# A change to a kernel

A Trainium2 kernel in raw Bass. Each change is traced through the code before it is run; then its result is given, and at the end why.

## The inputs

From the reference program:

~~~python
D_MODEL = 1024
BATCH = 1
SEQ = 512
DEPTH = 2
GRID_W = 64
CTX_LEN = 256
HEAD_DIM = 64
NA_HEADS = 4
NA_WIN_R = 8
NA_WIN_C = 16
NA_QCB = 16
NA_BAND = 32
FNET_GROUPS = 4
FNET_GROUP_DIM = 64
SWA_HEADS = 4
SWA_KV_HEADS = 2
SWA_WINDOW = 128
SWA_BLOCK = 128
HGRN_HEADS = 4
HGRN_DK = 64
HGRN_DV = 64
HGRN_CHUNK = 64
ROPE_THETA = 10000.0
EPS = 1e-6
W_A = NA_HEADS * HEAD_DIM
W_B = FNET_GROUPS * FNET_GROUP_DIM
W_C = SWA_HEADS * HEAD_DIM
W_C_KV = SWA_KV_HEADS * HEAD_DIM
W_DK = HGRN_HEADS * HGRN_DK
W_DV = HGRN_HEADS * HGRN_DV
D_MIX = W_A + W_B + W_C + W_DV
IN_SPLITS = (W_A, W_A, W_A, W_B, W_C, W_C_KV, W_C_KV, W_DK, W_DK, W_DK, W_DV, W_DV)
D_IN = sum(IN_SPLITS)
D_FF = -(-8 * D_MODEL // (3 * 256)) * 256
kernel_name = "hybrid_natten_fnet_swa_hgrn2_dit"
F32 = jnp.float32
_drawn_inputs = setup_inputs
def setup_inputs(seed: int = 0) -> dict:
    key = jax.random.key(seed)
    ks = jax.random.split(key, 20)
    nrm = lambda k, shape, s: jax.random.normal(k, shape, F32) * s
    return {
        'x': nrm(ks[0], (BATCH, SEQ, D_MODEL), 1.0),
        'c': nrm(ks[1], (BATCH, D_MODEL), 1.0),
        'ctx': nrm(ks[2], (BATCH, CTX_LEN, D_MODEL), 1.0),
        'c_ctx': nrm(ks[3], (D_MODEL,), 1.0),
        'w_ada': nrm(ks[4], (DEPTH, D_MODEL, 6 * D_MODEL), 0.5 * D_MODEL ** -0.5),
        'b_ada': nrm(ks[5], (DEPTH, 6 * D_MODEL), 0.02),
        'g_pre_mix': 1.0 + nrm(ks[6], (DEPTH, D_MODEL), 0.1),
        'g_post_mix': 1.0 + nrm(ks[7], (DEPTH, D_MODEL), 0.1),
        'g_pre_ffn': 1.0 + nrm(ks[8], (DEPTH, D_MODEL), 0.1),
        'g_post_ffn': 1.0 + nrm(ks[9], (DEPTH, D_MODEL), 0.1),
        'w_in': nrm(ks[10], (DEPTH, D_MODEL, D_IN), D_MODEL ** -0.5),
        'w_out': nrm(ks[11], (DEPTH, D_MIX, D_MODEL), D_MIX ** -0.5),
        'na_rpb': nrm(ks[12], (DEPTH, NA_HEADS, 2 * NA_WIN_R - 1, 2 * NA_WIN_C - 1), 0.2),
        'w_fnet': nrm(ks[13], (DEPTH, W_B, W_B), W_B ** -0.5),
        'swa_sink': nrm(ks[14], (DEPTH, SWA_HEADS), 1.0),
        'hgrn_lb_logits': nrm(ks[15], (2, DEPTH, W_DK), 1.0),
        'hgrn_norm_g': 1.0 + nrm(ks[16], (DEPTH, W_DV), 0.1),
        'w_ffn_in': nrm(ks[17], (DEPTH, D_MODEL, 2 * D_FF), D_MODEL ** -0.5),
        'w_ffn_out': nrm(ks[18], (DEPTH, D_FF, D_MODEL), D_FF ** -0.5),
    }
def setup_inputs(seed=0):
    import zlib
    import numpy as np
    out = dict(_drawn_inputs(seed))
    spreads = {}
    factors = {'na_rpb': 8.0, 'swa_sink': 8.0, 'hgrn_lb_logits': 3.341}
    for name, (base, spread) in spreads.items():
        noise = np.random.default_rng([zlib.crc32(name.encode()), seed]).standard_normal(out[name].shape)
        drawn = base * np.exp(spread * noise) if base else spread * noise
        out[name] = __import__('jax').numpy.asarray(drawn.astype(out[name].dtype))
    for name, factor in factors.items():
        out[name] = (out[name] * factor).astype(out[name].dtype)
    return out
~~~

## The kernel

This version passes the check below. Parts that the changes do not touch are left out, as marked.

~~~python
from contextlib import ExitStack
import numpy as np
import concourse.bass as bass
from concourse import mybir
from concourse.alu_op_type import AluOpType as ALU
ACT = mybir.ActivationFunctionType
AX_X = mybir.AxisListType.X
F32 = mybir.dt.float32
F32R = mybir.dt.float32r
U8 = mybir.dt.uint8
P = 128
D = 1024
NC = D // P
LAT, CTX = 512, 256
TOK = LAT + CTX
DEPTH = 2
DFF = 2816
GRID_W, ROWS = 64, LAT // 64
HD = 64
EPS = 1e-6
NEG = -1e30
SCALE = HD ** -0.5
KA, VA, KS, VS, FF, FB, IV, QA, UB, QS, QD, GD = 0, 2, 4, 5, 6, 8, 10, 12, 14, 16, 18, 20
N_PROJ, N_PROJ_CTX = 22, 12
FFN_CHUNKS = (8, 8, 6)
RING = 3
# ... lines 27 to 31 left out
RPB_W = 64
RPB_PAD = 16
BAND = 32
BAND0 = (0, 8, 24, 32)
LEVELS = 7
KEYS = 640
# ... lines 38 to 41 left out
    at = {"proj": g}
# ... lines 43 to 54 left out
def backwards(ap):
    dims = [list(d) for d in ap.ap]
    step, n = dims[-1]
    return bass.AP(ap.tensor, ap.offset + step * (n - 1), dims[:-1] + [[-step, n]])
# ... lines 59 to 64 left out
def attention_plan(kind, layer):
    return [(True, t) for t in range(4)] + ([(False, t) for t in range(2)] if layer < DEPTH - 1 else [])
def hybrid_kernel(nc, xT, cvec, wstream, adaT, badaT, gT, rpb, wf, sink, lbT, hgT, dftL, dftC, dftD, rotm,
                  rope, swamask, namask, lvmask, sqc, out):
    with ExitStack() as ctx:
        def sem(name):
            return ctx.enter_context(nc.semaphore(name))
# ... lines 72 to 76 left out
        def at(name, shape, dt, base, off=0):
            return nc.alloc_sbuf_tensor_at(name, shape, dt, offset=base + off)
        CH = TOK * 4
        r_x, r_h, r_big, r_f = region(NC * CH), region(2 * NC * CH), region(N_PROJ * CH), region(NC * CH)
# ... lines 81 to 86 left out
        u_t = at("u_t", [P, N_PROJ, TOK], F32, r_big)
# ... lines 88 to 93 left out
        f_t = at("f_t", [P, NC, TOK], F32, r_f)
# ... lines 95 to 101 left out
        def small(name, shape, dt=F32):
            n = int(np.prod(shape[1:])) * (4 if dt == F32 else 1)
            small_top[0] += (n + 31) // 32 * 32
            assert small_top[0] <= 5700
            return at(name, shape, dt, r_sm, small_top[0] - (n + 31) // 32 * 32)
        consts = small("consts", [P, 3, P])
        ones, ident, blockones = consts[:, 0], consts[:, 1], consts[:, 2]
# ... lines 109 to 116 left out
        eps_c = small("eps_c", [P, 1])
        sinks = small("sinks", [P, DEPTH, 4])
        sink8 = small("sink8", [P, DEPTH, 4])
        lbc = small("lbc", [P, 2, DEPTH, 2])
        lb = small("lb", [P, 2, 2])
# ... lines 122 to 154 stand in the diff
        hkt = [at(f"hkt{p}", [P, 2, TOK], F32, *a) for p, a in enumerate(((r_h, 36864), (r_big, (UB - 1) * CH)))]
        hd = [at(f"hd{p}", [P, 2, TOK // 2], F32, r_h, 43008 + 3072 * p) for p in range(2)]
        hms = at("hms", [P, TOK], F32, r_h, 43008)
        hs = [at(f"hs{p}", [P, TOK], F32, r_f, (6 + p) * CH) for p in range(2)]
        hq = [at(f"hq{p}", [P, 2, TOK], F32, r_big, 2 * p * CH) for p in range(2)]
        hv = [at(f"hv{p}", [P, 6, P], F32, r_big, (KS + p) * CH) for p in range(2)]
        ho = [at(f"ho{p}", [P, TOK], F32, r_big, b * CH) for p, b in enumerate((UB + 1, QA))]
        hst = [at(f"hst{p}", [P, 2, 6, P], F32, *a) for p, a in enumerate(((r_big, QS * CH), (r_h, 6144)))]
# ... lines 163 to 171 stand in the diff
        bank_free = [sem(f"block_bank_free{u}") for u in range(2)]
        hid_hi_done, hid_lo_done = sem("hid_hi_done"), sem("hid_lo_done")
        ada_ld = [sem(f"ada_loaded{u}") for u in range(2)]
        ada_done, ada_copied = sem("ada_products_done"), sem("ada_copied")
        x_ld = [sem(f"x_loaded{k}") for k in range(2)]
        s_in, s_cin, s_cb = sem("inputs_loaded"), sem("c_loaded"), sem("c_activated")
        s_out = sem("output_stored")
        consts_done = sem("small_consts_done")
        dve_chain, act_chain, pool_chain = sem("dve_chain"), sem("act_chain"), sem("pool_chain")
        sq_sum = sem("squares_summed")
        ada_0_ld = [sem(f"ada_first_loaded{k}") for k in range(ADA_FIRST)]
        ada_0_done = sem("ada_first_done")
        sq_ready, sq_used = sem("squares_ready"), sem("squares_used")
        rstd_ready = sem("rstd_ready")
        scaled = sem("scaled_ready")
        hhi_ready, hlo_ready = sem("h_hi_ready"), sem("h_lo_ready")
        x_upd, pn_m = sem("x_updated"), sem("post_norm_scaled")
        mix_done = sem("mixer_done")
        fn_ld, fn_a, fn_abe = sem("fnet_loaded"), sem("fnet_channels"), sem("fnet_channels_copied")
        fn_t, fn_te, fn_o = sem("fnet_tokens"), sem("fnet_tokens_copied"), sem("fnet_out")
        at_ld, rope_ld = sem("swa_masks_loaded"), sem("rope_tables_loaded")
# ... lines 193 to 202 stand in the diff
        hg_ld, hg_gate, hg_mc = sem("hgrn_masks_loaded"), sem("hgrn_gates"), sem("hgrn_masks_converted")
        hg_f = sem("hgrn_gates_bounded")
        def by_pair(name):
            return [sem(f"{name}{p}") for p in range(2)]
# ... lines 207 to 215 left out
        TP = [tile_counts(l) for l in range(DEPTH)]
        full = [l < DEPTH - 1 for l in range(DEPTH)]
        width = [TOK if f else LAT for f in full]
        MIXERS = 4
        phases = [(kind, l) for l in range(DEPTH) for kind in ("na", "swa")]
        unit0, tile0 = {}, {}
        nu = nt = 0
# ... lines 223 to 229 stand in the diff
            return ha[p][:, 0, off:off + 1], TOK
        def facing(rows, m, blocks):
            step, n = rows.ap[1]
            return bass.AP(rows.tensor, rows.offset, [list(rows.ap[0]), [step + m, 2], [2 * m, blocks], [1, m]])
        def decay_across(p, i, off, blocks, back):
            a, rows = totals(p, i, off)
# ... lines 236 to 239 left out
        LEVEL_AT = [0, 0] + [TOK - (TOK >> i) for i in range(1, LEVELS)]
# ... lines 241 to 243 left out
        def _(sp):
            for v in range(2):
                sp.dma_start(c_b[:, v], bass.AP(cvec.tensor, v * D, [[0, P], [1, D]])).then_inc(s_cin, 16)
# ... lines 247 to 287 left out
        def _(pool):
# ... lines 289 to 294 left out
            def link(ins):
                chain[0] += 1
                ins.then_inc(pool_chain, 1)
                pool.wait_ge(pool_chain, chain[0])
# ... lines 299 to 309 left out
            for k in range(2):
                half = xT.rearrange("(k c p) t -> k p c t", k=2, p=P)[k]
                pool.dma_start(x[:, NC // 2 * k:NC // 2 * (k + 1)], half).then_inc(x_ld[k], 16)
            pool.dma_start(bada[:], badaT).then_inc(s_in, 16)
            pool.dma_start(gcol[:], gT).then_inc(s_in, 16)
            pool.dma_start(sinks[:], bass.AP(sink.tensor, 0, [[0, P], [4, DEPTH], [1, 4]])).then_inc(s_in, 16)
# ... lines 316 to 319 left out
            for l in range(DEPTH):
# ... lines 321 to 323 left out
                    pool.wait_ge(ada_0_done, 4 * ADA_FIRST)
                pool.dma_start(fn_d[:], dftD).then_inc(fn_ld, 16)
                pool.dma_start(fn_l[:], dftL).then_inc(fn_ld, 16)
                pool.dma_start(fn_c[:], dftC).then_inc(fn_ld, 16)
# ... lines 328 to 365 stand in the diff
                    for i in range(N_OUT // 2):
                        ada_loads(12 + i, 1)
                        squares(tp["wout"], 2 * i, 2, T)
# ... lines 369 to 373 left out
        def _(act):
            chain = [0]
            def link(ins):
                chain[0] += 1
                ins.then_inc(act_chain, 1)
                act.wait_ge(act_chain, chain[0])
# ... lines 380 to 414 left out
            def inverse_root(T):
                act.wait_ge(sq_used, nsq[0])
                link(act.activation(lnms[:, 0:T], ps[2][:, 0:T], ACT.Ln, bias=eps_c[:, 0:1], scale=1.0 / D))
                act.activation(rstd[:, 0:T], lnms[:, 0:T], ACT.Exp, scale=-0.5).then_inc(rstd_ready, 1)
            def late_mean_square(T):
                act.activation(lnms[:, 0:T], f_t[:, NC - 1, 0:T], ACT.Square).then_inc(sq_ready, 1)
                nsq[0] += 1
                inverse_root(T)
            def pre_norm(T, ready):
                mean_square(x, T, ready)
                for c in range(NC):
                    for lo, hi, v in STREAMS[:2 if T == TOK else 1]:
                        act.wait_ge(scaled, nn[0] + 1)
                        nn[0] += 1
                        act.activation(h_hi[:, c, lo:hi], tmp[:, c % 2, lo:hi], ACT.Identity,
                                       bias=col_sh[:, c, v:v + 1]).then_inc(hhi_ready, 1)
# ... lines 431 to 460 stand in the diff
            act.activation(c_b[:].rearrange("p v d -> p (v d)"), c_b[:].rearrange("p v d -> p (v d)"),
                           ACT.Silu).then_inc(s_cb, 1)
            for u in range(2):
                act.wait_ge(raw_ld[u], 16)
                act.activation(w_hi[:, u].rearrange("p c n -> p (c n)"), raw[:, u], ACT.Copy).then_inc(w_hi_done, 1)
            for l in range(DEPTH):
                tp, T = TP[l], width[l]
                if l == 0:
# ... lines 469 to 472 left out
                    act.activation(lbt[:], lbt[:], ACT.Exp).then_inc(consts_done, 1)
# ... lines 474 to 548 left out
        def _(pe):
# ... lines 550 to 590 left out
            def fourier(l):
# ... lines 592 to 594 left out
                for j in range(T // P):
                    if j >= 2:
                        pe.wait_ge(fn_abe, done + j - 1)
                    for b in range(2):
                        mm = pe.matmul(ps[j % 2][:, 256 * b:256 * b + 256], u_t[:, UB + b, P * j:P * j + P],
# ... lines 600 to 602 left out
                for b in range(2):
                    for lo, hi, m, tab in ((0, LAT, 4, fn_l), (LAT, TOK, 2, fn_c))[:2 if T == TOK else 1]:
                        for j in range(m):
                            for part in range(2):
                                mm = pe.matmul(ps[b][:, lo:hi],
                                               fn_ab[:, lo // P + j, 256 * b + P * part:256 * b + P * part + P],
                                               tab[:, j, part], start=j + part == 0, stop=j == m - 1 and part == 1)
                    mm.then_inc(fn_t, 1)
                pe.wait_ge(fn_te, 2 * (l + 1))
                for n in range(2):
                    for lo, hi, _ in STREAMS[:2 if T == TOK else 1]:
                        for b in range(2):
                            mm = pe.matmul(ps[2 + n][:, lo:hi], fn_w[:, b, P * n:P * n + P], fn_f[:, b, lo:hi],
                                           start=b == 0, stop=b == 1)
                    mm.then_inc(fn_o, 1)
# ... lines 618 to 693 stand in the diff
                    for j in range(6):
                        mm = pe.transpose(ps[2][:, P * j:P * j + P], u_t[:, VS, P * j:P * j + P], ident)
                    mm.then_inc(at_pre, 1)
                    pe.wait_ge(rope_ld, 32 * (l + 1))
                    for n, blk in enumerate((KS, QS, QS + 1)):
                        if n >= 2:
                            pe.wait_ge(rope_d, 3 * l + n - 1)
# ... lines 701 to 711 stand in the diff
                        transposes(s - 2)
                    if s >= 3:
                        pv(s - 3)
            def level_products(p, i, T):
                m = 1 << i
                bank = ps[2 * p + i % 2]
                for c in range(T // P):
                    for g in range(2):
                        k0 = P * c + 64 * g
                        for j in range(2):
                            r = slice(64 * j, 64 * j + 64)
                            dst = bank[64 * g:64 * g + 64, 512 * j + 64 * c:512 * j + 64 * c + 64]
                            if i == LEVELS - 1:
                                q = hq[p][r, 1 - g, P * c + 64 - 64 * g:P * c + 128 - 64 * g]
                            else:
                                q = hq[p][r, 0, k0:k0 + 64]
                                q = bass.AP(q.tensor, q.offset, [list(q.ap[0]), [2 * m, 32 // m], [TOK + m, 2], [1, m]])
                                dst = dst.rearrange("p (n two m) -> p n two m", two=2, m=m)
                            mm = pe.matmul(dst, hs[p][r, k0:k0 + 64], q, start=True, stop=True)
                return mm
            def hgrn(l):
                T = width[l]
                pe.wait_ge(mix_done, MIXERS * l + 3)
                for p in range(2):
                    for c in range(6):
                        mm = pe.transpose(ps[2 * p][:, P * c:P * c + P], u_t[:, IV + p, P * c:P * c + P], ident)
# ... lines 738 to 828 left out
        def _(dve):
            chain = [0]
            def link(ins):
                chain[0] += 1
                ins.then_inc(dve_chain, 1)
                dve.wait_ge(dve_chain, chain[0])
# ... lines 835 to 908 left out
            def post_norm(l, gt, g, T):
# ... lines 910 to 914 left out
                for c in range(NC + 1):
                    if c < NC:
                        for lo, hi, v in st:
                            dve.scalar_tensor_tensor(f_t[:, c, lo:hi], f_t[:, c, lo:hi], col_gg[:, c, v:v + 1],
                                                     rstd[:, lo:hi], ALU.mult, ALU.mult).then_inc(pn_m, 1)
                    if c:
                        dve.wait_ge(pn_m, nm[0] + c * len(st))
                        dve.tensor_tensor(x[:, c - 1, 0:T], x[:, c - 1, 0:T], f_t[:, c - 1, 0:T], ALU.add)\
                           .then_inc(x_upd, 1)
                nm[0] += NC * len(st)
                nx[0] += NC
                dve.wait_ge(x_upd, nx[0])
# ... lines 927 to 938 stand in the diff
                        m = na_m[:, cb].unsqueeze(1).to_broadcast([P, ROWS, BAND])
                        r = na_r[:, cb % 2].rearrange("p (r h c) -> p r h c", r=ROWS, h=4)[:, :, h]
                        ins = dve.scalar_tensor_tensor(v, r, 1.0 / SCALE, m, ALU.mult, ALU.add)
# ... lines 942 to 984 stand in the diff
                        src = src.rearrange("p (b r c) -> p b r c", r=ROWS, c=16)
                    else:
                        o = P * i if lat else LAT + P * i
                        dst = dst[:, :, o:o + P]
                        src = src.rearrange("p (b t) -> p b t", b=2)
                    dve.tensor_copy(dst, src).then_inc(at_o, 1)
                if kind == "na":
# ... lines 992 to 1029 stand in the diff
                T = width[l]
                nch = T // P
                dve.wait_ge(mix_done, MIXERS * l + 3)
                dve.wait_ge(hg_ld, 16 * (l + 1))
# ... lines 1034 to 1042 left out
                for p in range(2):
# ... lines 1044 to 1050 left out
                    for d in range(2):
                        ins = dve.tensor_tensor(hq[p][:, 1 - d, 0:T], u_t[:, QD + p, 0:T],
# ... lines 1053 to 1097 left out
                for d in (1, 0):
                    for p in range(2):
                        dve.wait_ge(hg_ds[p], 2 * l + 2 - d)
                        for j, c in enumerate(ORDER[d][:5]):
# ... lines 1102 to 1104 left out
                            else:
                                at0 = chunk_decay + c
# ... lines 1107 to 1109 left out
                for p in range(2):
                    dve.wait_ge(hg_rs[p], l + 1)
                    link(dve.scalar_tensor_tensor(hatt[p][:, 0, 0:T], ps[2 * p][:, 0:T], hgain[:, l, p:p + 1],
                                                  hkt[p][:, 1, 0:T], ALU.mult, ALU.mult))
# ... lines 1114 to 1120 stand in the diff
                ins.then_inc(consts_done, 1)
                dve.wait_ge(consts_done, 3)
                link(dve.tensor_tensor(lb1[:], lbt[:, 0], lbt[:, 1], ALU.add))
                link(dve.reciprocal(lb1[:], lb1[:]))
# ... lines 1125 to 1185 left out
ORDER = ((4, 5, 0, 1, 2, 3), (5, 4, 3, 2, 1, 0))
# ... lines 1187 to 1191 left out
    tiles = []
    swa = np.r_[0:64, 128:192, 64:128, 192:256] + 8 * P
# ... lines 1194 to 1216 left out
    first = d % 32 < 16
# ... lines 1218 to 1222 left out
    swa = np.zeros((P, 3, 640), f)
    for kind in range(3):
        rel = np.arange(384) - P * kind - d[:, None]
        swa[:, kind, :384] = np.where(np.abs(rel) <= 128, 0, NEG)
    na = np.zeros((P, 4, BAND), f)
    for cb in range(4):
# ... lines 1229 to 1269 left out
~~~

## The check

Each version is built for the chip and then run in the instruction-level simulator with its race detector on. The run must end, and the outputs must be finite and agree with the reference within bounds. A version can fail by a data race, a semaphore race, a deadlock, NaN or inf, wrong values, a read of memory that it has not written, or a refusal by the build. The simulator fills memory that was never written with NaN and refuses most reads of bytes that still belong to an earlier tile. The race detector takes semaphore waits and drains, with what follows from them, as order. Queue order serves between TensorE's matmuls and transposes, except in the row-tile case below; on another engine it does not order a compute instruction's write after an earlier compute instruction's read, whatever the distance. It also counts as data races, when nothing orders them, two engines on one PSUM bank and 32-partition quadrant, reads included; two matmuls from different row tiles of one tiling mode into one bank and quadrant; and two Pool instructions in which different Q7 cores both read or both write the same 16 partitions, the cores being counted from each operand's start partition. A wait on an engine's compute instruction covers its earlier compute instructions. Most reads of SBUF or PSUM bytes last written under another tensor's name are refused, padding included.

## Change 1, to the kernel above

~~~diff
--- before.py
+++ after.py
@@ -122,33 +122,30 @@
         lb1 = small("lb1", [P, 2, 2])
         lbt = small("lbt", [P, 2, 2, 2])
         hgain = small("hgain", [P, DEPTH, 2])
-        mx = small("mx", [P, 2])
-        nb = small("nb", [P, 4])
-        sums = small("sums", [P, 4])
-        rinv = small("rinv", [P, 1])
+        mx = small("mx", [P, 2, 2])
+        nb = small("nb", [P, 3, 2])
+        sums = small("sums", [P, 3, 2])
+        rinv = small("rinv", [P, 3, 2])
         fn_l = at("fn_l", [P, 4, 2, LAT], F32, r_f)
         fn_c = at("fn_c", [P, 2, 2, CTX], F32, r_f, 16384)
         fn_d = at("fn_d", [P, 2 * P], F32, r_f, 20480)
         fn_w = at("fn_w", [P, 2, 2 * P], F32, r_f, 21504)
         fn_ab = at("fn_ab", [P, 6, 4 * P], F32, r_h)
         fn_f = at("fn_f", [P, 2, TOK], F32, r_h, 12288)
-        s_sb = at("s_sb", [P, 4, 656], F32, r_h)
-        p_sb = at("p_sb", [P, 3, 656], F32, r_h, 10496)
-        pt_sb = at("pt_sb", [P, 2, 640], F32, r_h, 18368)
-        na_b = at("na_b", [P, 9, 256], F32, r_h, 23488)
-        na_v = at("na_v", [P, 2, 2, 256], F32, r_h, 32704)
-        na_vc = at("na_vc", [P, 2, 256], F32, r_h, 36800)
-        na_m = at("na_m", [P, 4, BAND], F32, r_h, 38848)
-        na_r = at("na_r", [P, 2, 1024], F32, r_h, 39360)
-        na_q = at("na_q", [P, 2, 2, 2, P], F32, r_f, 4 * CH)
-        na_qc = at("na_qc", [P, 2, 2, CTX], F32, r_f, 4 * CH + 4096)
-        na_vs = at("na_vs", [P, 2, 2, 256], F32, r_f, 6 * CH + 2048)
-        qz = at("qz", [P, 2, 2, TOK], F32, r_big)
-        sw_m = at("sw_m", [P, 3, 640], F32, r_h, 23488)
-        sw_v = at("sw_v", [P, 6, P], F32, r_h, 31168)
+        s_sb = at("s_sb", [P, 3, 2, 656], F32, r_h)
+        pt_sb = at("pt_sb", [P, 2, 2 * KEYS], F32, r_h, 15744)
+        na_b = at("na_b", [P, 9, 256], F32, r_h, 25984)
+        na_v = at("na_v", [P, 2, 2, 256], F32, r_h, 35200)
+        na_m = at("na_m", [P, 4, BAND], F32, r_h, 39296)
+        na_r = at("na_r", [P, 2, 1024], F32, r_h, 39808)
+        na_q = at("na_q", [P, 2, 2, P], F32, r_f, 4 * CH)
+        na_vs = at("na_vs", [P, 2, 2, 256], F32, r_f, 4 * CH + 2048)
+        na_vc = at("na_vc", [P, 2, 256], F32, r_f, 6 * CH)
+        sw_m = at("sw_m", [P, 3, 640], F32, r_h, 25984)
+        sw_v = at("sw_v", [P, 6, P], F32, r_h, 33664)
+        sw_t = at("sw_t", [P, 2, LAT], F32, r_h, 36736)
         sw_cs = at("sw_cs", [P, 2, LAT], F32, r_big, 16 * CH - 4608)
         sw_r = at("sw_r", [P, P], F32, r_big, 16 * CH - 512)
-        sw_t = at("sw_t", [P, 2, LAT], F32, r_h, 38848)
         hk = [at(f"hk{p}", [P, 2, TOK], F32, r_h, 6144 * p) for p in range(2)]
         ha = [at(f"ha{p}", [P, 2, TOK], F32, r_h, 12288 + 6144 * p) for p in range(2)]
         hatt = [at(f"hatt{p}", [P, 2, TOK], F32, r_h, 24576 + 6144 * p) for p in range(2)]
@@ -163,9 +160,11 @@
         hmask = at("hmask", [P, LEVELS - 1, HD], U8, r_big, QS * CH)
         ident64 = at("ident64", [P, HD], F32, r_big, QS * CH + 6 * P * 4)
         hmask_f = at("hmask_f", [P, 2 * LEVELS, P], F32, r_big, QA * CH)
-        ps = [ctx.enter_context(nc.psum_tensor(f"ps{i}", [P, 1024], F32)) for i in range(4)]
-        ps_out = [ps[3][:, 0:512], ps[3][:, 512:1024]]
-        ps_v = ps[2][:, 512:1024]
+        psum = ctx.enter_context(nc.psum_tensor("psum", [P, 4096], F32))
+        ps = [psum[:, 1024 * i:1024 * i + 1024] for i in range(4)]
+        pt_ps = psum[:, 2048:2048 + 2 * KEYS]
+        ps_v = psum[:, 3072:3584].rearrange("p (j d) -> p j d", j=2)
+        ps_out = psum[:, 3584:3840]
         raw_ld = [sem(f"raw_loaded{u}") for u in range(RING)]
         w_hi_done, w_lo_done = sem("w_hi_done"), sem("w_lo_done")
         blk_done = sem("block_product_done")
@@ -193,10 +192,10 @@
         na_ld = [sem(f"na_bias_loaded{u}") for u in range(2)]
         na_mask = sem("na_mask_loaded")
         na_bias, na_st = sem("na_bias_ready"), sem("na_block_staged")
-        sw_st = sem("swa_queries_staged")
         at_pre, at_pre_c = sem("attention_v_transposed"), sem("attention_v_copied")
         rope_p, rope_d = sem("rope_rotated"), sem("rope_done")
-        at_s, at_n, at_p = sem("scores"), sem("score_max"), sem("probs")
+        at_s, at_m, at_n, at_p = sem("scores"), sem("score_max"), sem("score_max_negated"), sem("probs")
+        at_r, at_k = sem("prob_sums_inverted"), sem("sink_column_restored")
         at_t, at_tc, at_pv = sem("probs_transposed"), sem("probs_t_copied"), sem("pv_done")
         at_q, at_o = sem("probs_scaled"), sem("attention_out_copied")
         nv_t, nv_c = sem("na_v_transposed"), sem("na_v_copied")
@@ -223,7 +222,21 @@
         for ph in phases:
             unit0[ph], tile0[ph] = nu, nt
             tiles = attention_plan(*ph)
-            nu, nt = nu + 4 * len(tiles), nt + len(tiles)
+            nu, nt = nu + 2 * len(tiles), nt + len(tiles)
+        def heads(kind, r):
+            if kind == "na":
+                return [(2 * r + j, QA + r, r, j) for j in range(2)]
+            return [(2 * j + (r ^ j), QS + (r ^ j), j, r ^ j) for j in range(2)]
+        def local_keys(kind):
+            return 384 if kind == "swa" else 256
+        def key_count(kind, tile):
+            return local_keys(kind) * tile[0] + CTX
+        def score_columns(kind, s, tile):
+            if kind == "na":
+                return [1024 * (s % 2) + 512 * j + 256 - 256 * tile[0] for j in range(2)]
+            if tile[0]:
+                return [1024 * j + 128 for j in range(2)]
+            return [1024 * j + 512 * (s % 2) for j in range(2)]
         def totals(p, i, off):
             if i == 0:
                 return u_t[:, FF + p, 0:1], 2 * TOK
@@ -328,38 +341,38 @@
                 pool.dma_start(fn_w[:], wf[l]).then_inc(fn_ld, 16)
                 if l == 0:
                     ada_loads(1, 11)
-                pool.wait_ge(mix_done, MIXERS * l + 1)
-                for z in (na_q[64:128, :, :, 0], na_q[0:64, :, :, 1], na_qc[64:128, :, 0], na_qc[0:64, :, 1]):
-                    ins = pool.memset(z, 0.0)
-                ins.then_inc(na_st, 1)
-                for cb in range(4):
+                def stage(cb):
                     if cb >= 2:
-                        pool.wait_ge(at_s, unit0["na", l] + 4 * (cb - 1))
-                    pool.wait_ge(na_st, 5 * l + cb + 1)
-                    for p in range(2):
-                        v = u_t[:, VA + p, 0:LAT].rearrange("p (r c) -> p r c", c=GRID_W)
-                        ins = pool.tensor_copy(na_vs[:, cb % 2, p].rearrange("p (r c) -> p r c", c=BAND),
+                        pool.wait_ge(at_s, unit0["na", l] + 2 * (cb - 1))
+                    for r in range(2):
+                        v = u_t[:, VA + r, 0:LAT].rearrange("p (r c) -> p r c", c=GRID_W)
+                        ins = pool.tensor_copy(na_vs[:, cb % 2, r].rearrange("p (r c) -> p r c", c=BAND),
                                                v[:, :, BAND0[cb]:BAND0[cb] + BAND])
                     link(ins)
-                    for p in range(2):
-                        q = u_t[:, QA + p, 0:LAT].rearrange("p (r c) -> p r c", c=GRID_W)
-                        for h in range(2):
-                            a = slice(64 * h, 64 * h + 64)
-                            ins = pool.tensor_copy(na_q[a, cb % 2, p, h].rearrange("p (r c) -> p r c", c=16),
-                                                   backwards(q[a, :, 16 * cb:16 * cb + 16]))
-                    if full[l] and cb == 3:
-                        for h in range(2):
-                            a = slice(64 * h, 64 * h + 64)
-                            ins = pool.tensor_copy(na_qc[a, :, h], u_t[a, QA:QA + 2, LAT:TOK])
+                    for r in range(2):
+                        q = u_t[:, QA + r, 0:LAT].rearrange("p (r c) -> p r c", c=GRID_W)
+                        ins = pool.tensor_copy(na_q[:, cb % 2, r].rearrange("p (r c) -> p r c", c=16),
+                                               backwards(q[:, :, 16 * cb:16 * cb + 16]))
                     ins.then_inc(na_st, 1)
-                pool.wait_ge(mix_done, MIXERS * l + 2)
-                pool.memset(qz[64:128, :, 0], 0.0)
-                ins = pool.memset(qz[0:64, :, 1], 0.0)
-                if full[l]:
-                    for h in range(2):
-                        a = slice(64 * h, 64 * h + 64)
-                        ins = pool.tensor_copy(qz[a, :, h, LAT:TOK], u_t[a, QS:QS + 2, LAT:TOK])
-                ins.then_inc(sw_st, 1)
+                def normalise(kind, s):
+                    tile, u = attention_plan(kind, l)[s // 2], unit0[kind, l] + s
+                    n = key_count(kind, tile)
+                    pool.wait_ge(at_r, u + 1)
+                    if kind == "swa":
+                        a = (s + 1) % 2
+                        pool.tensor_copy(s_sb[:, s % 3, :, KEYS], sink8[:, l, a:4 - a:3 - 2 * a]).then_inc(at_k, 1)
+                    for j in range(2):
+                        p = s_sb[:, s % 3, j, KEYS - n:KEYS]
+                        pool.tensor_scalar(p, p, rinv[:, s % 3, j:j + 1], None, ALU.mult).then_inc(at_q, 1)
+                pool.wait_ge(mix_done, MIXERS * l + 1)
+                stage(0)
+                stage(1)
+                for s in range(2 * len(attention_plan("na", l))):
+                    normalise("na", s)
+                    if s % 2 == 1 and s // 2 < 2:
+                        stage(s // 2 + 2)
+                for s in range(2 * len(attention_plan("swa", l))):
+                    normalise("swa", s)
                 pool.wait_ge(mix_done, MIXERS * l + 4)
                 tp, T = TP[l], width[l]
                 if l == 0:
@@ -431,30 +444,27 @@
             def attention(kind, l):
                 tiles = attention_plan(kind, l)
                 u0 = unit0[kind, l]
-                U = 4 * len(tiles)
-                if kind == "swa":
-                    act.wait_ge(mix_done, MIXERS * l + 2)
-                else:
-                    act.wait_ge(mix_done, MIXERS * l + 1)
+                U = 2 * len(tiles)
+                k0 = sum(2 * len(attention_plan("swa", m)) for m in range(l))
+                act.wait_ge(mix_done, MIXERS * l + (1 if kind == "na" else 2))
                 for s in range(U + 2):
                     if s >= 2:
                         v = s - 2
-                        n = (384 if kind == "swa" else 256) * tiles[v // 4][0] + 256
+                        n = key_count(kind, tiles[v // 2])
                         act.wait_ge(at_t, u0 + v + 1)
                         if u0 + v >= 2:
                             act.wait_ge(at_pv, u0 + v - 1)
-                        act.activation(pt_sb[:, v % 2, 0:n], ps[2][:, 0:n], ACT.Copy).then_inc(at_tc, 1)
+                        act.activation(pt_sb[:, v % 2, 0:2 * n], pt_ps[:, 0:2 * n], ACT.Copy).then_inc(at_tc, 1)
                     if s < U:
-                        n = (384 if kind == "swa" else 256) * tiles[s // 4][0] + 256
+                        n = key_count(kind, tiles[s // 2])
                         last = KEYS + (kind == "swa")
                         act.wait_ge(at_n, u0 + s + 1)
-                        if u0 + s >= 3:
-                            act.wait_ge(at_t, u0 + s - 2)
-                        if u0 + s >= 4:
-                            act.wait_ge(at_q, u0 + s - 3)
-                        act.activation(p_sb[:, s % 3, KEYS - n:last], s_sb[:, s % 4, KEYS - n:last], ACT.Exp,
-                                       bias=nb[:, s % 4:s % 4 + 1], scale=SCALE,
-                                       accum_out=sums[:, s % 4:s % 4 + 1]).then_inc(at_p, 1)
+                        if kind == "swa" and s >= 3:
+                            act.wait_ge(at_k, k0 + s - 2)
+                        for j in range(2):
+                            p = s_sb[:, s % 3, j, KEYS - n:last]
+                            act.activation(p, p, ACT.Exp, bias=nb[:, s % 3, j:j + 1], scale=SCALE,
+                                           accum_out=sums[:, s % 3, j:j + 1]).then_inc(at_p, 1)
             for u in range(2):
                 act.sem_inc(bank_free[u], 1)
             act.wait_ge(s_cin, 32)
@@ -618,76 +628,77 @@
             def attention(kind, l):
                 tiles = attention_plan(kind, l)
                 u0, t0 = unit0[kind, l], tile0[kind, l]
-                U = 4 * len(tiles)
-                L = 384 if kind == "swa" else 256
-                def queries(t, h):
-                    lat, i = tiles[t]
-                    if kind == "na":
-                        return na_q[:, i % 2, h // 2, h % 2] if lat else na_qc[:, h // 2, h % 2, P * i:P * i + P]
-                    o = P * i if lat else LAT + P * i
-                    return qz[:, h % 2, h // 2, o:o + P]
+                U = 2 * len(tiles)
+                L = local_keys(kind)
                 def scores(s):
-                    t, h = s // 4, s % 4
-                    lat, i = tiles[t]
-                    bank = ps[s % 2]
-                    if u0 + s >= 2:
-                        pe.wait_ge(at_n, u0 + s - 1)
-                    kb = KA + h // 2 if kind == "na" else KS
-                    if lat:
-                        if kind == "na":
-                            keys = u_t[:, kb, 0:LAT].rearrange("p (r c) -> p r c", c=GRID_W)
-                            keys = keys[:, :, BAND0[i]:BAND0[i] + BAND]
-                            dst = bank[:, 256:512].rearrange("p (r c) -> p r c", c=BAND)
-                        else:
-                            first = P * min(max(i - 1, 0), 1)
-                            keys = u_t[:, kb, first:first + L]
-                            dst = bank[:, 512 - L:512]
-                        pe.matmul(dst, queries(t, h), keys, start=True, stop=True)
-                    pe.matmul(bank[:, 512:768], queries(t, h), u_t[:, kb, LAT:TOK],
-                              start=True, stop=True).then_inc(at_s, 1)
+                    lat, i = tiles[s // 2]
+                    same_columns_before = s - 1 if kind == "swa" and (lat or tiles[(s - 1) // 2][0]) else s - 2
+                    if same_columns_before >= 0:
+                        pe.wait_ge(at_m, 2 * (u0 + same_columns_before) + 2)
+                    at0 = score_columns(kind, s, tiles[s // 2])
+                    pair = heads(kind, s % 2)
+                    for local in range(lat, -1, -1):
+                        for j, (h, blk, _, _) in enumerate(pair):
+                            rows = slice(64 * j, 64 * j + 64)
+                            kb = KA + s % 2 if kind == "na" else KS
+                            q = u_t[rows, blk, P * i:P * i + P] if lat else u_t[rows, blk, LAT + P * i:LAT + P * i + P]
+                            if kind == "na" and lat:
+                                q = na_q[rows, i % 2, s % 2]
+                            if not local:
+                                at1 = at0[j] + L * lat
+                                dst, keys = psum[:, at1:at1 + CTX], u_t[rows, kb, LAT:TOK]
+                            elif kind == "na":
+                                dst = psum[:, at0[j]:at0[j] + L].rearrange("p (r c) -> p r c", c=BAND)
+                                keys = u_t[rows, kb, 0:LAT].rearrange("p (r c) -> p r c", c=GRID_W)
+                                keys = keys[:, :, BAND0[i]:BAND0[i] + BAND]
+                            else:
+                                first = P * min(max(i - 1, 0), 1)
+                                dst, keys = psum[:, at0[j]:at0[j] + L], u_t[rows, kb, first:first + L]
+                            mm = pe.matmul(dst, q, keys, start=True, stop=True)
+                    mm.then_inc(at_s, 1)
                 def transposes(v):
-                    n = L * tiles[v // 4][0] + 256
-                    pe.wait_ge(at_q, u0 + v + 1)
+                    n = key_count(kind, tiles[v // 2])
                     if u0 + v >= 1:
                         pe.wait_ge(at_tc, u0 + v)
-                    for j in range(n // P):
-                        o = KEYS - n + P * j
-                        mm = pe.transpose(ps[2][:, P * j:P * j + P], p_sb[:, v % 3, o:o + P], ident)
+                    for j in range(2):
+                        pe.wait_ge(at_q, 2 * (u0 + v) + j + 1)
+                        for c in range(n // P):
+                            o = KEYS - n + P * c
+                            mm = pe.transpose(pt_ps[:, n * j + P * c:n * j + P * c + P], s_sb[:, v % 3, j, o:o + P], ident)
                     mm.then_inc(at_t, 1)
                 def pv(v):
-                    t, h = v // 4, v % 4
+                    t, r = v // 2, v % 2
                     lat, i = tiles[t]
-                    n = L * lat + 256
+                    n = key_count(kind, tiles[t])
                     pe.wait_ge(at_tc, u0 + v + 1)
-                    if h == 0 and t0 + t >= 2:
-                        pe.wait_ge(at_o, t0 + t - 1)
-                    if kind == "na" and h == 0:
+                    if r == 0 and t:
+                        pe.wait_ge(at_o, t0 + t)
+                    if kind == "na" and r == 0:
                         pe.wait_ge(nv_c, 5 * l + (i + 2 if lat else 1))
-                    a = 64 * (h % 2)
-                    dst = ps_out[(t0 + t) % 2][a:a + 64, P * (h // 2):P * (h // 2) + P]
-                    for j in range(n // P):
-                        local = j < L // P and lat
-                        if kind == "na":
-                            val = (na_v[:, i % 2, j] if local else na_vc[:, j - L // P * lat])[:, HD * h:HD * h + HD]
-                        else:
-                            row = min(max(i - 1, 0), 1) + j if local else 4 + j - L // P * lat
-                            val = sw_v[:, row, HD * (h // 2):HD * (h // 2) + HD]
-                        mm = pe.matmul(dst, val, pt_sb[:, v % 2, P * j:P * j + P], start=j == 0,
-                                       stop=j == n // P - 1, skip_group_check=True)
+                    for c in range(n // P):
+                        local = c < L // P and lat
+                        for j, (h, _, blk, half) in enumerate(heads(kind, r)):
+                            dst = ps_out[64 * half:64 * half + 64, P * blk:P * blk + P]
+                            if kind == "na":
+                                val = (na_v[:, i % 2, c] if local else na_vc[:, c - L // P * lat])[:, HD * h:HD * h + HD]
+                            else:
+                                row = min(max(i - 1, 0), 1) + c if local else 4 + c - L // P * lat
+                                val = sw_v[:, row, HD * j:HD * j + HD]
+                            mm = pe.matmul(dst, val, pt_sb[:, v % 2, n * j + P * c:n * j + P * c + P], start=c == 0,
+                                           stop=c == n // P - 1, skip_group_check=True)
                     mm.then_inc(at_pv, 1)
                 def band_v(i):
-                    pe.wait_ge(na_st, 5 * l + i + 2)
+                    pe.wait_ge(na_st, 4 * l + i + 1)
                     pe.wait_ge(nv_c, 5 * l + i + 1)
                     for j in range(2):
                         for p in range(2):
-                            mm = pe.transpose(ps_v[:, 256 * j + P * p:256 * j + P * p + P],
-                                              na_vs[:, i % 2, p, P * j:P * j + P], ident)
+                            mm = pe.transpose(ps_v[:, j, P * p:P * p + P], na_vs[:, i % 2, p, P * j:P * j + P], ident)
                     mm.then_inc(nv_t, 1)
                 pe.wait_ge(mix_done, MIXERS * l + (1 if kind == "na" else 2))
                 if kind == "na":
                     for j in range(2):
                         for p in range(2):
-                            mm = pe.transpose(ps_v[:, 256 * j + P * p:256 * j + P * p + P],
+                            mm = pe.transpose(ps_v[:, j, P * p:P * p + P],
                                               u_t[:, VA + p, LAT + P * j:LAT + P * j + P], ident)
                     mm.then_inc(nv_t, 1)
                 else:
@@ -701,11 +712,10 @@
                         pe.matmul(ps[n % 2][:, 0:LAT], sw_r[:], u_t[:, blk, 0:LAT], start=True, stop=True)\
                           .then_inc(rope_p, 1)
                     pe.wait_ge(rope_d, 3 * l + 3)
-                    pe.wait_ge(sw_st, l + 1)
                     pe.wait_ge(at_pre_c, l + 1)
                 for s in range(U + 3):
-                    if kind == "na" and s % 4 == 0 and s // 4 < 4:
-                        band_v(s // 4)
+                    if kind == "na" and s % 2 == 0 and s // 2 < 4:
+                        band_v(s // 2)
                     if s < U:
                         scores(s)
                     if 2 <= s < U + 2:
@@ -927,12 +937,11 @@
             def attention(kind, l):
                 tiles = attention_plan(kind, l)
                 u0, t0 = unit0[kind, l], tile0[kind, l]
-                U = 4 * len(tiles)
-                L = 384 if kind == "swa" else 256
+                U = 2 * len(tiles)
                 f0 = 0 if kind == "na" else 4
                 def band_bias(cb):
                     if cb >= 2:
-                        dve.wait_ge(at_n, u0 + 4 * (cb - 1))
+                        dve.wait_ge(at_m, 2 * (u0 + 2 * (cb - 1)))
                     dve.wait_ge(na_ld[cb % 2], 16 * ROWS * (2 * l + cb // 2 + 1))
                     for h in range(4):
                         v = na_b[:, 4 * (cb % 2) + h].rearrange("p (r c) -> p r c", c=BAND)
@@ -942,43 +951,38 @@
                     ins.then_inc(na_bias, 1)
                     dve.wait_ge(na_bias, 4 * l + cb + 1)
                 def score_max(s):
-                    t, h = s // 4, s % 4
-                    lat, i = tiles[t]
-                    n = L * lat + 256
+                    lat, i = tiles[s // 2]
+                    n = key_count(kind, tiles[s // 2])
                     dve.wait_ge(at_s, u0 + s + 1)
-                    if u0 + s >= 4:
-                        dve.wait_ge(at_p, u0 + s - 3)
-                    if u0 + s >= 2:
-                        dve.wait_ge(at_n, u0 + s - 1)
-                    dst, src = s_sb[:, s % 4, KEYS - n:KEYS], ps[s % 2][:, 768 - n:768]
-                    if kind == "swa":
-                        bias = sw_m[:, (0, 1, 1, 2)[i], :] if lat else sw_m[:, 0, 384:640]
-                    elif lat:
-                        first = 4 * (i % 2) + h
-                        bias = na_b[:, first:9:8 - first, :]
-                        dst, src = (a.rearrange("p (k c) -> p k c", k=2) for a in (dst, src))
+                    if s >= 3:
+                        dve.wait_ge(at_t, u0 + s - 2)
+                    for j, (h, _, _, _) in enumerate(heads(kind, s % 2)):
+                        at0 = score_columns(kind, s, tiles[s // 2])[j]
+                        dst, src = s_sb[:, s % 3, j, KEYS - n:KEYS], psum[:, at0:at0 + n]
+                        if kind == "swa":
+                            bias = sw_m[:, (0, 1, 1, 2)[i], :] if lat else sw_m[:, 0, 384:640]
+                        elif lat:
+                            first = 4 * (i % 2) + h
+                            bias = na_b[:, first:9:8 - first, :]
+                            dst, src = (a.rearrange("p (k c) -> p k c", k=2) for a in (dst, src))
+                        else:
+                            bias = na_b[:, 8, :]
+                        dve.tensor_tensor_reduce(dst, src, bias, 1.0, -3e38, ALU.add, ALU.max,
+                                                 mx[:, s % 2, j:j + 1]).then_inc(at_m, 1)
+                    dve.wait_ge(at_m, 2 * (u0 + s) + 2)
+                    if kind == "na":
+                        dve.tensor_scalar(nb[:, s % 3], mx[:, s % 2], -SCALE, None, ALU.mult).then_inc(at_n, 1)
                     else:
-                        bias = na_b[:, 8, :]
-                    link(dve.tensor_tensor_reduce(dst, src, bias, 1.0, -3e38, ALU.add, ALU.max,
-                                                  mx[:, s % 2:s % 2 + 1]))
-                    if kind == "na":
-                        dve.tensor_scalar(nb[:, h:h + 1], mx[:, s % 2:s % 2 + 1], -SCALE, None, ALU.mult)\
-                           .then_inc(at_n, 1)
-                    else:
-                        dve.tensor_scalar(nb[:, h:h + 1], mx[:, s % 2:s % 2 + 1], sink8[:, l, h:h + 1],
-                                          -SCALE, ALU.max, ALU.mult).then_inc(at_n, 1)
-                def normalise(v):
-                    n = L * tiles[v // 4][0] + 256
-                    dve.wait_ge(at_p, u0 + v + 1)
-                    if u0 + v:
-                        dve.wait_ge(at_q, u0 + v)
-                    link(dve.reciprocal(rinv[:], sums[:, v % 4:v % 4 + 1]))
-                    p = p_sb[:, v % 3, KEYS - n:KEYS]
-                    dve.tensor_scalar(p, p, rinv[:], None, ALU.mult).then_inc(at_q, 1)
+                        a = s % 2
+                        dve.scalar_tensor_tensor(nb[:, s % 3], mx[:, s % 2], -SCALE, sinks[:, l, a:4 - a:3 - 2 * a],
+                                                 ALU.mult, ALU.min).then_inc(at_n, 1)
+                def invert_sums(v):
+                    dve.wait_ge(at_p, 2 * (u0 + v) + 2)
+                    dve.reciprocal(rinv[:, v % 3], sums[:, v % 3]).then_inc(at_r, 1)
                 def out_copy(t):
                     lat, i = tiles[t]
-                    dve.wait_ge(at_pv, u0 + 4 * t + 4)
-                    src, dst = ps_out[(t0 + t) % 2][:, 0:2 * P], f_t[:, f0:f0 + 2, :]
+                    dve.wait_ge(at_pv, u0 + 2 * t + 2)
+                    src, dst = ps_out, f_t[:, f0:f0 + 2, :]
                     if kind == "na" and lat:
                         dst = dst[:, :, 0:LAT].rearrange("p b (r c) -> p b r c", c=GRID_W)
                         dst = backwards(dst[:, :, :, 16 * i:16 * i + 16])
@@ -992,38 +996,38 @@
                     dve.wait_ge(mix_done, MIXERS * l + 1)
                     dve.memset(na_b[:, 8], 0.0)
                     dve.wait_ge(nv_t, 5 * l + 1)
-                    dve.tensor_copy(na_vc[:].rearrange("p j d -> p (j d)"), ps_v).then_inc(nv_c, 1)
+                    dve.tensor_copy(na_vc[:], ps_v).then_inc(nv_c, 1)
                     dve.wait_ge(na_mask, 16 * (l + 1))
                 else:
                     dve.wait_ge(at_pre, l + 1)
                     dve.tensor_copy(sw_v[:].rearrange("p j d -> p (j d)"), ps[2][:, 0:TOK]).then_inc(at_pre_c, 1)
                     dve.wait_ge(rope_ld, 32 * (l + 1))
-                    link(dve.tensor_copy(s_sb[:, :, KEYS:KEYS + 1], sink8[:, l].unsqueeze(2)))
+                    for k in range(3):
+                        a = k % 2
+                        ins = dve.tensor_copy(s_sb[:, k, :, KEYS], sink8[:, l, a:4 - a:3 - 2 * a])
+                    link(ins)
                     for n, blk in enumerate((KS, QS, QS + 1)):
                         dve.wait_ge(rope_p, 3 * l + n + 1)
                         if 3 * l + n:
                             dve.wait_ge(rope_d, 3 * l + n)
                         dve.tensor_tensor(sw_t[:, 0], ps[n % 2][:, 0:LAT], sw_cs[:, 1], ALU.mult)
                         link(dve.tensor_tensor(sw_t[:, 1], u_t[:, blk, 0:LAT], sw_cs[:, 0], ALU.mult))
-                        if n == 0:
-                            ins = dve.tensor_tensor(u_t[:, blk, 0:LAT], sw_t[:, 0], sw_t[:, 1], ALU.add)
-                        else:
-                            for h in range(2):
-                                a = slice(64 * h, 64 * h + 64)
-                                ins = dve.tensor_tensor(qz[a, n - 1, h, 0:LAT], sw_t[a, 0], sw_t[a, 1], ALU.add)
-                        ins.then_inc(rope_d, 1)
+                        dve.tensor_tensor(u_t[:, blk, 0:LAT], sw_t[:, 0], sw_t[:, 1], ALU.add).then_inc(rope_d, 1)
                     dve.wait_ge(at_ld, 16 * (l + 1))
                 for s in range(U + 3):
-                    if kind == "na" and s % 4 == 0 and s // 4 < 4:
-                        dve.wait_ge(nv_t, 5 * l + s // 4 + 2)
-                        dve.tensor_copy(na_v[:, s // 4 % 2].rearrange("p j d -> p (j d)"), ps_v).then_inc(nv_c, 1)
-                        band_bias(s // 4)
+                    if kind == "na" and s % 2 == 0 and s // 2 < 4:
+                        band_bias(s // 2)
                     if s < U:
                         score_max(s)
+                    if kind == "na" and s % 2 == 1 and s // 2 < 4:
+                        dve.wait_ge(nv_t, 5 * l + s // 2 + 2)
+                        if s >= 5:
+                            dve.wait_ge(at_pv, u0 + s - 3)
+                        dve.tensor_copy(na_v[:, s // 2 % 2], ps_v).then_inc(nv_c, 1)
                     if 1 <= s <= U:
-                        normalise(s - 1)
-                    if s >= 3 and (s - 3) % 4 == 3:
-                        out_copy((s - 3) // 4)
+                        invert_sums(s - 1)
+                    if s >= 3 and (s - 3) % 2 == 1:
+                        out_copy((s - 3) // 2)
                 dve.wait_ge(at_o, t0 + len(tiles))
                 dve.sem_inc(mix_done, 1)
             def hgrn(l):
@@ -1114,7 +1118,8 @@
                     link(dve.tensor_tensor(f_t[:, 6 + p, 0:T], hatt[p][:, 0, 0:T], u_t[:, GD + p, 0:T], ALU.mult))
                 dve.sem_inc(mix_done, 1)
             def gate_bounds():
-                dve.tensor_scalar(sink8[:], sinks[:], 1.0 / SCALE, None, ALU.mult)
+                link(dve.tensor_scalar(sink8[:], sinks[:], 1.0 / SCALE, None, ALU.mult))
+                dve.tensor_scalar(sinks[:], sinks[:], -1.0, None, ALU.mult)
                 link(dve.tensor_tensor(lb[:], lbc[:, :, 0], lbc[:, :, 1], ALU.max))
                 for j in range(2):
                     ins = dve.tensor_tensor(lbt[:, j], lbc[:, :, j], lb[:], ALU.subtract)
~~~

### Trace

1. The diff in order.
   - Small tensors: `mx` [P,2,2], `nb`, `sums`, `rinv` [P,3,2].
   - Layout: `s_sb` becomes three slots of two heads, `p_sb`, `qz` and `na_qc` go, `pt_sb` holds two heads, and most `na_*` and `sw_*` offsets move.
   - PSUM: one tensor `psum` with views `ps`, `pt_ps`, `ps_v`, `ps_out`.
   - Semaphores: `sw_st` goes; `at_m`, `at_r`, `at_k` arrive.
   - Helpers `heads`, `key_count`, `score_columns`; units are halved.
   - Pool: stages without zero halves and normalises.
   - ScalarE: in-place Exp.
   - TensorE: 64-row matmuls in pairs.
   - VectorE: `score_max`, `invert_sums`, moved `na_v` copy, `sinks` negated.

2. SBUF bytes in `r_h` (2·8·3072 = 49152). `s_sb` is 3·2·656·4 = 15744; `pt_sb` 2·1280·4 = 10240 ends at 25984; `na_b` 9216 ends at 35200; `na_v` 4096 ends at 39296; `na_m` 512 ends at 39808; `na_r` 8192 ends at 48000. For swa, `sw_m` 7680 ends at 33664, `sw_v` 3072 at 36736, `sw_t` 4096 at 40832. All lie inside. In `r_f`, `na_q` takes 2048 and `na_vs` 4096 from 4·CH, exactly 6·CH; `na_vc` 2048 follows. Swa outputs write `f_t` blocks 4 and 5, after na has ended. Small growth is about 100 bytes, partly absorbed by 32-byte rounding; the assertion's full sum cannot be formed.

3. PSUM columns. na scores: unit s uses 1024·(s%2)+512·j+256−256·lat, length 512 for lat, so banks 0,1 and 2,3. Context tiles: start 512·j+256, n=256, inside the bank. `pt_ps` columns 2048..3327: banks 4, 5 and half of 6. `ps_v` is 3072..3583, bank 6. `ps_out` 3584..3839, bank 7. For na, 2n = 1024, so `pt_ps` stops at 3071 and misses bank 6. Swa lat: n=640, 2n=1280 reaches 3327, and `ps_v` is unused there. Each transpose writes 128 columns at a multiple of 128, inside one bank.
   Swa lat scores: 1024j+128, L=384 to 1024j+512, then context 512..768 of that pair. Heads use banks 0,1 and 2,3. Swa context tiles: 1024j+512(s%2).

4. Row tiles. Head j=0 contracts rows 0..63, j=1 rows 64..127. Both write all 128 partitions. Could they meet in one bank? na: banks 0 and 1 of the pair; swa: banks 0,1 against 2,3; swa context: bank s%2 against 2+s%2. Row tiles never share a bank within a unit. Across units: na unit 2 reuses banks of unit 0 with the same j, and waits for `at_m`. In swa context, bank 2j+s%2 keeps j. Between na and swa, `mix_done` separates. K=128 matmuls before in those banks, such as the rope products in `ps[n % 2]` columns 0..511 (banks 0 and 2), are followed by `rope_d` waits.

5. Score reuse. `same_columns_before` in na is s−2: wait 2·(u0+s−2)+2, both reductions of unit s−2. In swa lat it is s−1. First swa context unit s=8: tiles[7//2] is lat, so s−1=7. s=9: tiles[4] is not lat, so 7 is already covered by queue order, wait s−2=7. s=10 waits 8. Unit s=0 in swa: −1 makes the comparison skip. `tiles[-1//2]` is only evaluated when lat is false, which s=0 never is.
   TensorE writing bank 1 for unit 9 while VectorE reads bank 0 is legal.

6. `at_m` is a counter raised twice per unit by VectorE. Unit count `U` is na l0 12, swa l0 12, na l1 8, swa l1 8. The VectorE wait 2·(u0+s)+2 matches.

7. `s_sb` slot reuse: `score_max(s)` waits `at_t` ≥ u0+s−2, unit s−3 transposed, hence its normalise too. At s<3 of a phase, the phase boundary waits `at_o` for all tiles, which follows every pv. Exp by ScalarE waits `at_n`; in swa column KEYS holds the sink, restored by Pool with `at_k`. Slot s%3 restoration in unit s is for unit s+3, whose parity is (s+1)%2: a=(s+1)%2. Restoration follows `at_r`, thus Exp. Exp at s≥3 waits k0+s−2, meaning unit s−3's restoration. k0 for l=1 is 12. Correct. Initially a=k%2 for slots 0..2, units 0..2. Correct. The slice `a:4-a:3-2a`: a=0 gives 0:4:3 = heads 0,3; a=1 gives 1:3:1 = heads 1,2. `heads("swa",0)`: j=0 head 0; j=1 head 2+(0^1)=3. r=1: j=0 head 1, j=1 head 2. Matches.

8. Is the last Pool restore of layer 0 ordered with the next writer of those bytes? `at_k` is followed on Pool by `at_q` operations; TensorE waits `at_q` for the unit and a wait on an instruction covers the earlier ones. Ordered.

9. `sums` and `nb` slots: `nb[s%3]` is rewritten at s after `at_t` of s−3, which implies the Exp. `mx[s%2]` is written after `nb` of s−2 read it on the same VectorE queue; queue order does not order a write after an earlier read. Does a wait lie between? `score_max(s)` waits `at_t` ≥ u0+s−2, unit s−3 only. However `invert_sums(s−2)`, issued at iteration s−1, waits `at_p` for unit s−2, and Exp of s−2 waited `at_n` of s−2, which is the `nb` write. Iteration s comes later, so the order holds. `rinv[v%3]` is rewritten at v=s−1: Pool's read of unit v−3 is done through `at_q`, then `at_t` ≥ u0+s−2 before s, covering unit s−3 but v−3 = s−4; fine. At s=U no `score_max` runs: v−3=U−4, covered by `score_max(U−1)` waiting unit U−4. `sums[s%3]` by Exp of s, read by reciprocal of s−3: `at_n` of s follows it on VectorE. Exactly covered.

10. Phase starts: swa `mx[0]` at s=0 follows many waits. `pt_sb` reuse waits `at_pv` of v−2. `pt_ps` waits `at_tc`. `ps_out`: r==0 and t waits `at_o` for t0+t. For t=0 earlier phases ended by `at_o`.

11. pv row and column tiles: K=128, outputs at partitions 64·half, columns P·blk. In na, heads (half 0 and 1) share blk=r: different quadrants. In swa r=0: (blk 0, half 0), (blk 1, half 1); r=1: (blk 0, half 1), (blk 1, half 0). Two groups open at once lie in different quadrants, so `start` clearing does not cross. For r=1 na, start in bank 7 clears bits of r=0, whose groups are complete, and the data stays, as the Trainium skill's PSUM page describes. na query base: `heads` na gives blk QA+r, half j, matching rows 64j. Swa rows: head h=2j+(r^j) needs query rows 64j for kv head j. Block QS+(r^j) rows 64j. That demands a weight layout with heads 0,2 in block QS and 1,3 in QS+1; but the output goes to half r^j, block j, original order. The old code used `qz[:, h % 2, h // 2]`, where rows 64·(h%2) of block n... 

12. Resolving that. Old: `qz[a, n-1, h, ...]` with rows a=64h of block n−1, index [block, half], then `qz[:, h % 2, h // 2]` reads block h%2, half h//2. So head h lived in block h%2, rows 64·(h//2). New head 2j+(r^j): block r^j = h%2, rows 64j = h//2. It matches; the prepared permutation in the `swa` row list already supplies it.

13. na V staging. `na_vs[cb%2]` rewrite waits `at_s` ≥ unit0+2(cb−1), the first unit of band cb−1 is issued after... unit index 2(cb−1)−1 is the last unit of tile cb−2, and `band_v(cb−2)` precedes it on TensorE. Pool calls stage(2) after `normalise(1)`, and `stage(3)` after normalise(3). TensorE at s=4 needs `na_st` for band 2; `normalise(1)` needs Exp 1, reached on s≤2. No cycle. `na_st` counts 4 per layer, `band_v(i)` waits 4l+i+1.

14. `na_v` copy moved: at s=1 `nv_t` 5l+2, at s=3 5l+3. `band_v(1)` at s=2 waits `nv_c` 5l+2, made at VectorE s=1 after `score_max(1)`. pv(0) at TensorE s=3 waits `nv_c` 5l+2. VectorE at s=5 writes `na_v[0]`: waits `at_pv` u0+2, units 0 and 1, issued by TensorE at s=3,4; these need `at_tc` 1 and 2, `at_o` no. At s=7 it waits u0+4: pv(2), pv(3) at TensorE s=5,6. pv(2) has r=0,t=1 and waits `at_o` t0+1: `out_copy(0)` runs on VectorE at (s−3)=1, s=4. Fine. pv(3) needs normalise(3), hence reciprocal 3 at VectorE s=4. At s=6, TensorE: `band_v(3)` waits `nv_c` 5l+4, VectorE s=5. `scores(6)` needs `at_m` of 4. Then transposes(4), needing `at_q` of unit 4: reciprocal(4) at VectorE s=5, after the copy. Then pv(3). VectorE s=6 `score_max(6)` needs `at_t` of 3, done at TensorE s=5. Closes without a cycle. pv(4) at TensorE s=7 needs `at_o` for t=2, `out_copy(1)` at VectorE s=6, which waits pv(3), TensorE s=6. Fine.

15. `band_bias(2)` at s=4 rewrites `na_b` slot 0 after `at_m` of 2·(u0+2): both units of tile 0. ScalarE order: at s it copies v=s−2 then Exp s. Copy v needs transposes(v), issued at TensorE s=v+2 after scores(v+2), which need only `at_m` of v; no cycle. Swa scores(s) need `at_m` of s−1, and score_max(s−1) needs `at_t` of s−4, transposed at TensorE s−2. No cycle.

16. PSUM bank sharing between engines. Bank 6: na `ps_v` against `pt_ps`, none. Swa at layer start: `ps[2][:,0:768]`, banks 4,5. Swa lat transposes wait `at_tc`, covering ScalarE; the first waits `at_tc` u0+0 and `at_pre_c`. Swa scores: TensorE unit s writes banks 0..3 only after VectorE ended s−1. na: unit s writes one bank pair as VectorE reads the other. Bank 7: `out_copy` against pv ordered by `at_o`/`at_pv`.

17. Pool operands: `tensor_scalar` and copies are SBUF only. Pool j=0 and j=1 each touch all partitions, same cores. Pool `normalise` writes in place after `at_r`, which covers `at_p`. Pool reads `sink8`, written in `gate_bounds` under `link`, before any `at_r`. `sinks` negated in place directly after the linked read; `nb` = min(−SCALE·mx, −sink), with the Exp of SCALE·sink8 = sink. Consistent. The write has no link of its own; the following `link` waits a later VectorE instruction, which covers it.

18. Unwritten reads: Exp reads KEYS column only in swa. In na `last`=KEYS. `na_q` full rows are written by two copies. u_t query blocks for swa after `rope_d` 3l+3. `sw_t` overlaps old `na_m`/`na_r`, whose readers end before `mix_done`. Swa V transposes read `u_t` VS. `sw_m` load offsets sit in `na_b` and `na_v`; its DMA wait is among left-out lines, in the unchanged region. The old `sw_m` also overlaid `na_b`, so a wait for na's end is needed by both; `na_r` and `na_m` loads for na now sit at 39296 and up, previously 38848, near the same users. `fn_ab` and `fn_f` bytes precede na.

19. Pool lost the wait for `mix_done` 4l+2. Its first swa act waits `at_r`, which follows. The Pool queue in na holds `link` inside `stage`; `chain` stays consistent. `tensor_copy` to `na_q` rewrite for cb=2 follows `at_s` of tile 0's second unit. Fine.

20. Weighing: no certain fault emerged. The riskiest new access is the in-place reuse of `s_sb` slots by four engines, closed by `dve.wait_ge(at_t, u0 + s - 2)` and `act.wait_ge(at_k, k0 + s - 2)`. Left-out DMA waits keep some doubt. The forecast is a pass.

Verdict before the run: it passes the check (chance of passing: 73 in 100).

### Result

The version passed the check. It also gave the right result on a Trainium2 chip.

## Why change 1 passed

A near version failed with a data race:

~~~text
PsumBankConflict: PSUM bank conflict (core 0): DVE READ(psum) and the earlier PE WRITE(psum) both use PSUM bank 6, partitions 0-31, and nothing orders them: the earlier instruction is PE instruction #1167 and engine DVE is only synchronized with PE instructions through #1152.
Prior Instruction I-3890 :  PE Matmult out=[dt.float32@psum_set+3328:[[4096, 64], [1, 128]]] in=[dt.float32@pt_sb_96_set+384:[[2560, 128], [1, 128]], dt.float32@na_vc_103_set+256:[[512, 128], [1, 64]]] start_tensor_calc=False stop_tensor_calc=True tile_size=(128, 64) tile_position=(0, 0) 
[cut]
~~~

From that version to this one (the hunks that bear on the fault; 2 others are left out):

~~~diff
--- before.py
+++ after.py
@@ -164,7 +164,6 @@
         ps = [psum[:, 1024 * i:1024 * i + 1024] for i in range(4)]
         pt_ps = psum[:, 2048:2048 + 2 * KEYS]
-        ps_out = [psum[:, 3328:3584], psum[:, 3584:3840]]
-        ps_v = psum[:, 3072:3328]
-        ps_v = bass.AP(ps_v.tensor, ps_v.offset, [list(ps_v.ap[0]), [768, 2], [1, 256]])
+        ps_v = psum[:, 3072:3584].rearrange("p (j d) -> p j d", j=2)
+        ps_out = psum[:, 3584:3840]
         raw_ld = [sem(f"raw_loaded{u}") for u in range(RING)]
         w_hi_done, w_lo_done = sem("w_hi_done"), sem("w_lo_done")
@@ -673,6 +672,6 @@
                     n = key_count(kind, tiles[t])
                     pe.wait_ge(at_tc, u0 + v + 1)
-                    if r == 0 and t0 + t >= 2:
-                        pe.wait_ge(at_o, t0 + t - 1)
+                    if r == 0 and t:
+                        pe.wait_ge(at_o, t0 + t)
                     if kind == "na" and r == 0:
                         pe.wait_ge(nv_c, 5 * l + (i + 2 if lat else 1))
@@ -680,5 +679,5 @@
                         local = c < L // P and lat
                         for j, (h, _, blk, half) in enumerate(heads(kind, r)):
-                            dst = ps_out[(t0 + t) % 2][64 * half:64 * half + 64, P * blk:P * blk + P]
+                            dst = ps_out[64 * half:64 * half + 64, P * blk:P * blk + P]
                             if kind == "na":
                                 val = (na_v[:, i % 2, c] if local else na_vc[:, c - L // P * lat])[:, HD * h:HD * h + HD]
@@ -984,5 +983,5 @@
                     lat, i = tiles[t]
                     dve.wait_ge(at_pv, u0 + 2 * t + 2)
-                    src, dst = ps_out[(t0 + t) % 2], f_t[:, f0:f0 + 2, :]
+                    src, dst = ps_out, f_t[:, f0:f0 + 2, :]
                     if kind == "na" and lat:
                         dst = dst[:, :, 0:LAT].rearrange("p b (r c) -> p b r c", c=GRID_W)
~~~

The easiest break was sharing a PSUM bank between the V staging area and the attention outputs. The near version put `ps_out` at `psum[:, 3328:3584]` and `psum[:, 3584:3840]`, and `ps_v` at 3072 to 3327 plus a half 768 columns on, at 3840 to 4095. Banks hold 512 columns, so bank 6 and bank 7 each carried both kinds of data.

The message names a PE write at column 3328 with an `na_vc` operand: a natten product into the even output half. The DVE read in bank 6 is likely the `na_v` copy of `ps_v`, since `out_copy` waits `at_pv` for the whole tile. VectorE's waits up to that copy reached PE only to #1152, not to #1167. Different columns do not help: the message and the Trainium skill's PSUM page both count bank by 32-partition quadrant.

Here `ps_v = psum[:, 3072:3584]` is all of bank 6 and `ps_out = psum[:, 3584:3840]` lies in bank 7. In the natten phase `pt_ps` stops at column 3071, so the V transposes (the opening ones and `band_v`) and their copies meet only each other, through `nv_t` and `nv_c`. One output area needs a stricter wait: `if r == 0 and t: pe.wait_ge(at_o, t0 + t)` holds the next tile's products until `out_copy` has read bank 7.

The trace in hindsight. The forecast was right. Steps 3 and 16 closed the bank risk, though briefly; step 20 ranked `s_sb` reuse above it.

Step 2 is false in "Small growth is about 100 bytes": the four tensors go from 44 to 88 bytes, and each pads to 32 before and after, so growth is zero.

Step 16 is false in "only after VectorE ended s−1": swa units 9 to 11 of layer 0 wait only for s−2, since s−1 used the other bank of each pair.

Step 18 is false in "`sw_m` load offsets sit in na_b and na_v": `sw_m` ends at 33664, before `na_v` at 35200; `sw_v` and `sw_t` are what reach `na_v`. That step rested on left-out DMA waits, and the pass settles that doubt for the checker.

To carry over. When a change re-cuts PSUM into views, list the 512-column banks each view touches, and for every bank held by two views find the wait between the engine reading one and TensorE writing the other, even when their columns differ.
